# A change to a kernel

A Trainium2 kernel in raw Bass. Each change is traced through the code before it is run; then its result is given, and at the end why.

## The inputs

From the reference program:

~~~python
D_MODEL = 1024
BATCH = 1
SEQ = 512
DEPTH = 2
DEC_BATCH = 8
DEC_SEQ = 4
PAST_LEN = 256
PAGE_SIZE = 128
HEAD_DIM = 64
MIX_WIDTH = D_MODEL
N_GDN_HEADS = (MIX_WIDTH // 2) // HEAD_DIM
GDN_W = N_GDN_HEADS * HEAD_DIM
N_NSA_HEADS = (MIX_WIDTH - GDN_W) // HEAD_DIM
NSA_W = N_NSA_HEADS * HEAD_DIM
N_KV_HEADS = max(1, N_NSA_HEADS // 4)
GQA_GROUP = N_NSA_HEADS // N_KV_HEADS
KV_W = N_KV_HEADS * HEAD_DIM
CONV_W = 4
GDN_CHUNK = 64
CMP_BLOCK = 32
SEL_BLOCK = 64
TOP_K = 16
WINDOW = 512
NSA_QBLOCK = 64
WIN_QBLOCK = 128
D_FF = 4 * D_MODEL
ROPE_THETA = 10000.0
NORM_EPS = 1e-6
PROJ_WIDTHS = (3 * GDN_W, GDN_W, N_GDN_HEADS, N_GDN_HEADS, NSA_W, 6 * KV_W, 3 * N_NSA_HEADS)
D_PROJ = sum(PROJ_WIDTHS)
kernel_name = 'hymba_gdn_nsa_step'
_drawn_inputs = setup_inputs
def setup_inputs(seed: int = 0) -> dict:
    key = jax.random.key(seed)
    ks = jax.random.split(key, 24)
    f32 = jnp.float32
    n_pages = PAST_LEN // PAGE_SIZE
    n_pool = (DEC_BATCH * n_pages * 5) // 4
    win_buf = min(WINDOW, PAST_LEN)
    def nrm(k, shape, scale):
        return jax.random.normal(k, shape, f32) * scale
    page_table = jax.random.permutation(ks[3], n_pool)[:DEC_BATCH * n_pages].reshape(DEC_BATCH, n_pages).astype(jnp.int32)
    dt = jnp.exp(jax.random.uniform(ks[11], (DEPTH, N_GDN_HEADS), f32, math.log(1e-3), math.log(1e-1)))
    return {
        'x_prompt': nrm(ks[0], (BATCH, SEQ, D_MODEL), 1.0),
        'x_sample': nrm(ks[1], (DEC_BATCH, DEC_SEQ, D_MODEL), 1.0),
        'cache_kv': nrm(ks[2], (DEPTH, n_pool, N_KV_HEADS, PAGE_SIZE, 4, HEAD_DIM), 1.0),
        'page_table': page_table,
        'state_win': nrm(ks[4], (DEPTH, DEC_BATCH, win_buf, 2, N_KV_HEADS, HEAD_DIM), 1.0),
        'state_gdn': nrm(ks[5], (DEPTH, DEC_BATCH, N_GDN_HEADS, HEAD_DIM, HEAD_DIM), 0.1),
        'state_conv': nrm(ks[6], (DEPTH, DEC_BATCH, CONV_W - 1, 3 * GDN_W), 1.0),
        'norm_mix': 1.0 + nrm(ks[7], (DEPTH, D_MODEL), 0.02),
        'w_in': nrm(ks[8], (DEPTH, D_MODEL, D_PROJ), D_MODEL ** -0.5),
        'conv_w': nrm(ks[9], (DEPTH, CONV_W, 3 * GDN_W), CONV_W ** -0.5),
        'a_log': jnp.log(jax.random.uniform(ks[10], (DEPTH, N_GDN_HEADS), f32, 1.0, 16.0)),
        'dt_bias': dt + jnp.log(-jnp.expm1(-dt)),
        'gdn_norm': 1.0 + nrm(ks[12], (DEPTH, HEAD_DIM), 0.02),
        'cmp_pe_k': nrm(ks[13], (DEPTH, CMP_BLOCK, HEAD_DIM), 0.2),
        'cmp_w_k': nrm(ks[14], (DEPTH, CMP_BLOCK, HEAD_DIM, HEAD_DIM), (CMP_BLOCK * HEAD_DIM) ** -0.5),
        'cmp_pe_v': nrm(ks[15], (DEPTH, CMP_BLOCK, HEAD_DIM), 0.2),
        'cmp_w_v': nrm(ks[16], (DEPTH, CMP_BLOCK, HEAD_DIM, HEAD_DIM), (CMP_BLOCK * HEAD_DIM) ** -0.5),
        'w_out': nrm(ks[17], (DEPTH, MIX_WIDTH, D_MODEL), MIX_WIDTH ** -0.5),
        'norm_mlp': 1.0 + nrm(ks[18], (DEPTH, D_MODEL), 0.02),
        'w_up': nrm(ks[19], (DEPTH, D_MODEL, D_FF), D_MODEL ** -0.5),
        'w_down': nrm(ks[20], (DEPTH, D_FF, D_MODEL), D_FF ** -0.5),
        'norm_final': 1.0 + nrm(ks[21], (D_MODEL,), 0.02),
    }
def setup_inputs(seed=0):
    import zlib
    import numpy as np
    out = dict(_drawn_inputs(seed))
    spreads = {}
    factors = {}
    for name, (base, spread) in spreads.items():
        noise = np.random.default_rng([zlib.crc32(name.encode()), seed]).standard_normal(out[name].shape)
        drawn = base * np.exp(spread * noise) if base else spread * noise
        out[name] = jnp.asarray(drawn.astype(out[name].dtype))
    for name, factor in factors.items():
        out[name] = (out[name] * factor).astype(out[name].dtype)
    return out
~~~

## The kernel

This version passes the check below. Parts that the changes do not touch are left out, as marked.

~~~python
from contextlib import ExitStack
import numpy as np
import concourse.bass as bass
from concourse import mybir
F32 = mybir.dt.float32
F32R = mybir.dt.float32r
I32 = mybir.dt.int32
ALU = mybir.AluOpType
ACT = mybir.ActivationFunctionType
AX = mybir.AxisListType
P = 128
D = 1024
SEQ = 512
DEPTH = 2
NB = 8
NT = 4
NS = NB * NT
TOK = SEQ + NS
HALF = TOK // 2
PAST = 256
PAGE = 128
HD = 64
NH = 8
KVH = 2
GQA = NH // KVH
# ... lines 26 to 28 left out
CMP = 32
# ... lines 30 to 37 left out
N_POOL = NB * (PAST // PAGE) * 5 // 4
# ... lines 39 to 44 left out
D_PROJ = O_GATE + 3 * NH
assert SEQ // SEL <= TOP_K and PAST // SEL + 1 <= TOP_K
assert SEQ <= WINDOW and PAST + NT <= WINDOW
TT = SEQ // P
NCP = SEQ // CMP
# ... lines 50 to 55 stand in the diff
NGROUP = DFF // GROUP
BASE = 8
NPG = NB * (PAST // PAGE)
LEVELS = [16, 32, 64]
SCALE = HD ** -0.5
FRONT = 20
SMALLW = 2 * NH + 3 * NH
CONSTS = {}
def _consts():
# ... lines 65 to 67 left out
    t["ident"] = (k == i)
# ... lines 69 to 71 left out
    for name, c in (("p", CHUNK), ("s", NT)):
# ... lines 73 to 85 left out
    new = np.arange(NT)[None, :]
# ... lines 87 to 104 left out
    at, cols = 0, []
# ... lines 106 to 115 left out
        self.sem, self.n = sem, 0
    def on(self, instruction):
        instruction.then_inc(self.sem, 1)
        self.n += 1
        return self.n
def build(nc, A, O):
    ctx = ExitStack()
    with ctx:
        def sb(name, shape, dt=F32, into=ctx):
            return into.enter_context(nc.sbuf_tensor(name, shape, dt))
        def sb2(name, shape, into=ctx):
# ... lines 127 to 132 left out
        def S(name):
            if name not in signals:
                signals[name] = Signal(ctx.enter_context(nc.semaphore(name)))
            return signals[name]
        setup = ctx.enter_context(nc.semaphore("setup_loaded"))
        ps = ctx.enter_context(nc.psum_tensor("ps", [P, 8, 512], F32))
# ... lines 139 to 152 left out
        sig = sb("sig", [P, TT + 1, 4 * NH])
# ... lines 154 to 156 left out
        def C(name, rows=P, cols=None):
            at, n = CONSTS[name]
            return cst[0:rows, at:at + (cols or n)]
        def bc(ap, n):
            return ap.unsqueeze(2).to_broadcast([ap.shape[0], ap.shape[1], n])
        def mid(ap, n):
            return ap.unsqueeze(1).to_broadcast([ap.shape[0], n, ap.shape[1]])
        with ExitStack() as gdn_ctx:
# ... lines 165 to 182 left out
            u = sb("u", [P, NH, HD], into=gdn_ctx)
            with ExitStack() as prep_ctx:
                names = ["a", "b", "c", "d", "e", "f"]
                prep = {n: sb("prep_" + n, [P, 2, 4, P], into=prep_ctx) for n in names}
            with ExitStack() as conv_ctx:
                xs = sb("xs", [P, 12, NB, CONV - 1 + NT], into=conv_ctx)
                pre = sb("pre", [P, 3, TOK], into=conv_ctx)
                sq = sb("sq", [P, 4, TOK], into=conv_ctx)
                cmul = sb("cmul", [P, 12, NS], into=conv_ctx)
                r_a = sb("r_a", [P, 2, TOK], into=conv_ctx)
            with ExitStack() as sample_ctx:
                um = sb("um", [NS, NH, NB, HD], into=sample_ctx)
                xuT = sb("xuT", [P, 4, 2, NS], into=sample_ctx)
                sadd = qkm[:, (TT - 1) % 2].rearrange("p a b -> p (a b)").rearrange("p (a b d) -> p a b d", a=2, b=NB)
        with ExitStack() as nsa_ctx:
            past_keys = sb("past_keys", [P, KT * TOK], into=nsa_ctx)
            kselT, kwinT = (past_keys[:, NB * (PAST + NT) * i:NB * (PAST + NT) * (i + 1)].rearrange(
                "p (b t) -> p b t", b=NB) for i in range(2))
            nsaT = sb("nsaT", [P, 10, TOK], into=nsa_ctx)
            rows = sb("rows", [P, 2, 2, NB, 2, P], into=nsa_ctx)
            krows = rows[:, 0].rearrange("p s b g e -> p (s b g e)")
            kz = krows[:, 0:4 * SEQ].rearrange("p (s g n) -> p s g n", s=2, g=KVH)
            pc = krows[:, 4 * SEQ:5 * SEQ].rearrange("p (q h n) -> p q h n", q=TT, h=NH)
            pcT = krows[:, 5 * SEQ:6 * SEQ].rearrange("p (q n) -> p q n", q=TT)
# ... lines 207 to 224 stand in the diff
            scaled = h_flat[:, 2048:2048 + 6 * HD].rearrange("p (a s d) -> p a s d", a=2, s=3)
        with ExitStack() as mlp_ctx:
            mix_hi = sb("mix_hi", [P, KT, TOK], F32R, mlp_ctx)
            uT, uT_r = sb2("uT", [P, 8, TOK], mlp_ctx)
            u_hi = sb("u_hi", [P, 8, TOK], F32R, mlp_ctx)
            w_hi_mlp = sb("w_hi_mlp", [P, 4, KT * P], F32R, mlp_ctx)
        cmp_in = [h_flat[:, 0:(NCA + 1) * CMP],
                  wring[:, 0:2, :].rearrange("p a b -> p (a b)")[:, 0:(NCA + 1) * CMP]]
        def whole(pair, rows=P):
            return ps[0:rows, 2 * pair:2 * pair + 2, 0:HALF]
# ... lines 235 to 238 left out
        def tile_len(q):
            return P if q < TT else NS
        def cols(q):
            return slice(P * q, P * q + tile_len(q))
        def par(h):
            return slice(HD * (h % 2), HD * (h % 2) + HD)
# ... lines 245 to 252 left out
        def front_chunks(l):
# ... lines 254 to 268 left out
            for c, name in enumerate(("cmp_w_k", "cmp_w_v")):
                dst = wring[:, (14 + c) % NSLOT, :].rearrange("p (c e) -> p c e", c=CMP)
                src = A[name][l].rearrange("c d e -> d c e")
                out[14 + c] = [(dst[HD * g:HD * (g + 1)], src) for g in range(KVH)]
            for c in range(4):
# ... lines 274 to 276 left out
                for g in range(KVH):
                    rows = w_out[(NH + GQA * g) * HD:(NH + GQA * (g + 1)) * HD, n0:n1]
# ... lines 279 to 300 left out
        def high(n):
# ... lines 302 to 307 left out
            at = (n - first) % len(slots)
# ... lines 309 to 334 left out
        def mlp_split_high(act, m, i):
# ... lines 336 to 343 left out
            nc.scalar.activation(w_hi_mlp[i % 4], wslot(c)[:, :, col:col + P], ACT.Copy).then_inc(
# ... lines 345 to 373 left out
        def norm_scalar(act, use, sq_of, ring, between=()):
# ... lines 375 to 386 left out
        def norm_vector(v, use, g, out, high=None, between=()):
# ... lines 388 to 393 left out
            v.wait_ge(S("v_step").sem, S("v_step").n)
# ... lines 395 to 408 left out
        with nc.Fori(0, DEPTH) as l:
            with nc.Block() as block:
                @block.sync
                def _(sp):
# ... lines 413 to 417 left out
                    def load(c):
                        if c >= NSLOT:
                            sp.wait_ge(*used(c - NSLOT))
                        for dst, src in chunks[c]:
                            sp.dma_start(dst, src).then_inc(ld[c % NSLOT].sem, 16)
# ... lines 423 to 426 left out
                    sp.dma_start(O["win_past"][l], A["state_win"][l][:, NT:PAST]).then_inc(S("window_kept").sem, 16)
# ... lines 428 to 445 left out
                    for b in range(NB):
                        for kv in range(2):
                            sp.dma_start(rows[:, kv, 1, b], win[:, b][:, :, P * kv:P * (kv + 1)]).then_inc(
                                S("window_in").sem, 16)
                    for b in range(NB):
                        for pg in range(2):
# ... lines 452 to 454 left out
                            for g in range(KVH):
                                src = page[0, g]
                                cc = slice(HD * g, HD * (g + 1))
                                sp.dma_start(rows[:, :, 0, b, pg, cc], src[:, 2:4, :]).then_inc(S("pages_in").sem, 16)
                                sp.dma_start(cmp_rows[:, b, pg, :, cc], src[:, 0:2, :]).then_inc(S("pages_in").sem, 16)
# ... lines 460 to 462 left out
                    sp.dma_start(O["rows_T"][l], nsaT[:, 4:10, :]).then_inc(S("rows_stored").sem, 16)
# ... lines 464 to 466 left out
                    with sp.Fori(0, NGROUP) as m:
                        up = A["w_up"][l].rearrange("(k p) n -> p k n", p=P)
                        down = A["w_down"][l].rearrange("(m k p) n -> m p k n", p=P, k=8)[m]
                        for c in range(8):
                            if c < 4:
                                sp.wait_ge(S("res").sem, m * 8 + 2 * (c + 1))
                                src = up[:, :, bass.ds(m * GROUP + c * SLOT, SLOT)]
                            else:
                                sp.wait_ge(S("up").sem, m * 8 + 2 * (c - 3))
                                src = down[:, :, (c - 4) * SLOT:(c - 3) * SLOT]
                            sp.dma_start(wslot(c), src).then_inc(ld[c % NSLOT].sem, 16)
# ... lines 478 to 480 left out
                def _(t):
                    def mm(out, lhsT, rhs, start=True, stop=True):
                        return t.matmul(out, lhsT, rhs, start=start, stop=stop, skip_group_check=True)
# ... lines 484 to 508 left out
                    def head_spread(i, pair, src):
                        r = slice(32 * i, 32 * i + 32)
                        at, n = CONSTS["headspread"]
# ... lines 512 to 546 left out
                    def prepare(q):
# ... lines 548 to 560 left out
                        for hf in range(2):
                            b0 = 2 + 3 * hf
                            for h in range(4):
                                hh = 4 * hf + h
                                for s in range(2):
                                    at = 2 * P * s + P * (h // 2)
# ... lines 567 to 649 left out
                    def scan_w(n):
                        q, rows = chunk(n)
# ... lines 652 to 660 left out
                    def scan_state(n):
                        q, rows = chunk(n)
# ... lines 663 to 671 left out
                    def scan_output(n):
                        q, rows = chunk(n)
# ... lines 674 to 699 left out
                    for hp in range(4):
                        for h in (2 * hp, 2 * hp + 1):
                            t.wait_ge(S("um_odd" if h % 2 else "um_even").sem, h // 2 + 1)
                            x = mm(ps[par(h), 3 + hp, :], kdec[0:NS, TT % 2, h, :], um[:, h, :, :].rearrange("p b e -> p (b e)"))
# ... lines 704 to 716 left out
                    for i, n in enumerate(ROPED):
                        if i >= 4:
                            t.wait_ge(S("rope_sin").sem, i - 3)
                        for h in range(2):
                            x = mm(ps[:, 2 * (i % 4) + h, 0:HALF], C("rot"), nsaT[:, n, HALF * h:HALF * (h + 1)])
                        S("rot").on(x)
                    t.wait_ge(S("rope_sin").sem, len(ROPED))
                    for s in range(2):
                        for q in range(TT):
# ... lines 726 to 736 stand in the diff
                        if i % 2 == 0:
                            t.wait_ge(S("pages_in").sem, 16 * 64)
                        if i >= 2:
                            t.wait_ge(S("kpast_out").sem, i - 1)
                        bank = 6 + i % 2
                        if i % 2 == 0:
                            for pg in range(2):
                                t.transpose(ps[:, bank, P * pg:P * (pg + 1)], rows[:, 0, 0, b, pg, :], C("ident"))
                                x = t.transpose(ps[:, bank, P * (2 + pg):P * (3 + pg)], rows[:, 0, 1, b, pg, :], C("ident"))
                            S("kpast_turned").on(x)
                        else:
                            for s in range(2):
                                for pg in range(2):
                                    x = t.transpose(ps[:, bank, P * (2 * s + pg):P * (2 * s + pg + 1)],
                                                    cmp_rows[:, b, pg, s, :], C("ident"))
                            S("kpast_turned").on(x)
                    t.wait_ge(S("kpast_out").sem, 2 * NB)
                    t.wait_ge(S("cmp_in_ready").sem, 4)
                    t.wait_ge(S("v_copied").sem, 2)
                    for s in range(2):
                        t.wait_ge(ld[(14 + s) % NSLOT].sem, landed(14 + s))
                        w = wring[:, (14 + s) % NSLOT, :].rearrange("p (c e) -> p c e", c=CMP)
                        for g in range(KVH):
                            r = slice(HD * g, HD * (g + 1))
                            for c in range(CMP):
                                x = mm(ps[r, s, 0:NCA + 1], w[r, c, :],
                                       cmp_in[s][r, :].rearrange("p (n c) -> p n c", c=CMP)[:, :, c],
# ... lines 764 to 776 stand in the diff
                    for q in range(TT):
                        for j in range(GQA):
                            at = KVH * NCP * (GQA * q + j)
                            x = mm(ps[:, 6, at:at + KVH * NCP], nsaT[:, j, P * q:P * (q + 1)],
                                   ckz.rearrange("p g n -> p (g n)"))
                    S("compressed_tensor").on(x)
                    def scores(uu):
                        q, h = divmod(uu, NH)
                        if uu == 0:
                            t.wait_ge(S("cv_out").sem, 1)
# ... lines 787 to 790 left out
                        for s in range(2):
                            x = mm(ps[:, 2 * (uu % 2) + s, 0:P * (q + 1)], nsaT[:, h % GQA, P * q:P * (q + 1)],
# ... lines 793 to 806 left out
                    def values_of(uu):
# ... lines 808 to 815 left out
                        for s in range(2):
                            t.wait_ge(S(f"pT_out{s}").sem, uu + 1)
                            for kt in range(q + 1):
                                mm(out[:, HD * s:HD * (s + 1)], attT[:, s, P * kt:P * (kt + 1)],
                                   vtp[:, s, kt, HD * g:HD * (g + 1)], start=(kt == 0), stop=(kt == q))
                        S("nsa").on(mm(out[:, 2 * HD:3 * HD], pcT[:, q, :], cvb[:, h, :]))
                    def outputs(q):
                        t.wait_ge(S("o_added").sem, NH * (q + 1))
                        t.wait_ge(S("pT_out0").sem, min(NH * (q + 1) + 1, UNITS))
                        for j in range(GQA):
                            x = t.transpose(ps[:, 4, P * j:P * (j + 1)],
                                            osum[:, q % 2, j, :, :].rearrange("p g d -> p (g d)"), C("ident"))
# ... lines 828 to 831 left out
                    for q in range(TT):
                        x = t.transpose(ps[:, 7, P * q:P * (q + 1)], pc[:, q].rearrange("p h n -> p (h n)"), C("ident"))
# ... lines 834 to 837 left out
                    t.wait_ge(S("o_scaled").sem, UNITS)
                    t.wait_ge(S("qs_ready").sem, 3)
                    t.wait_ge(S("knew_out").sem, 2)
                    for g in range(2):
                        for b4 in range(4):
# ... lines 843 to 870 stand in the diff
                        c, col, _ = tiles[n]
                        t.wait_ge(S("w_low").sem, n + 1)
                        if d >= 3:
                            t.wait_ge(S("res_added").sem, d - 2)
# ... lines 875 to 900 left out
                def _(act):
# ... lines 902 to 911 left out
                    for n in range(12):
                        src = out_of(n)
# ... lines 914 to 962 left out
                    def prepare(q):
                        n = tile_len(q)
                        def out(sem, name, hf, bank, wait):
                            act.wait_ge(S(wait).sem, S(sem).n + 1)
                            S(sem).on(A1(prep[name][0:n, hf, :, 0:n], heads4(ps[0:n, bank, :], n), ACT.Copy))
# ... lines 968 to 988 left out
                        for hf in range(2):
                            act.wait_ge(S("wu").sem, 2 * q + hf + 1)
                            S("wT_out").on(A1(wqT[:, 0, 2 * hf:2 * hf + 2, 0:n],
                                              ps[:, 4 + 3 * hf, 0:2 * P].rearrange("p (a i) -> p a i", a=2)[:, :, 0:n],
                                              ACT.Copy))
                    def scan_out(n):
                        act.wait_ge(S("oS").sem, n + 1)
                        S("oS_out").on(A1(mixT[:, 0:4, HD * n:HD * (n + 1)],
                                          ps[:, 1, 0:4 * HD].rearrange("p (a i) -> p a i", a=4), ACT.Copy))
# ... lines 998 to 1007 left out
                    for n in range(N_GDN, N_GDN + AHEAD):
                        split_high(act, n)
                    for n in range(N_GDN, N_TILES):
                        S("proj_out").on(A1(halves(nsaT[:, n - N_GDN, :]), out_of(n), ACT.Copy))
# ... lines 1012 to 1023 stand in the diff
                        for g in range(KVH):
                            r = slice(HD * g, HD * (g + 1))
                            S("kz_ready").on(A1(kz[r, s, g, :], nsaT[r, 6 + 2 * s, 0:SEQ], ACT.Copy))
                    act.wait_ge(S("compressed_vector").sem, 3)
                    S("compressed_scalar").on(A1(pc, pc, ACT.Exp, scale=SCALE))
                    def softmax(uu):
# ... lines 1030 to 1034 left out
                        for s in range(2):
                            S("p_exp").on(A1(att[:, z, s, 0:n], ps[:, 2 * z + s, 0:n], ACT.Exp,
                                             bias=stat[:, 8 * z + 2 + s:8 * z + 3 + s], scale=SCALE,
                                             accum_out=stat[:, 8 * z + 4 + s:8 * z + 5 + s]))
                    def turned(uu):
# ... lines 1040 to 1043 left out
                        S("pT_out0").on(A1(attT[:, 0, 0:n], ps[:, 4, 0:n], ACT.Copy))
                    def outputs(q):
                        act.wait_ge(S("o_turned").sem, q + 1)
                        S("o_out").on(A1(mixT[:, 4:8, cols(q)], heads4(ps[:, 4, :], P), ACT.Copy))
                    for what, i in SCHEDULE[:2]:
                        softmax(i)
                    act.wait_ge(S("compressed_tensor").sem, 2)
                    S("compressed_scalar").on(A1(pcT.rearrange("p q n -> p (q n)"), ps[:, 7, :], ACT.Copy))
                    for what, i in SCHEDULE[2:]:
                        if what != "v":
# ... lines 1054 to 1070 stand in the diff
                        split_high(act, n)
                    for k in range(KT):
                        S("mix_high").on(A1(mix_hi[:, k, :], mixT[:, k, :], ACT.Copy))
                    for n in range(N_TILES + AHEAD, N_TILES + AHEAD + 2):
                        split_high(act, n)
# ... lines 1076 to 1078 left out
                    def mlp_group(m, last):
                        for i in range(16):
# ... lines 1081 to 1084 left out
                            if 1 <= i < 9:
                                act.wait_ge(S("u_square").sem, m * 8 + i)
                                A1(u_hi[:, i - 1, :], uT[:, i - 1, :], ACT.Copy).then_inc(S("u_high").sem, 1)
# ... lines 1088 to 1091 left out
                def _(v):
                    def done(sem, instruction):
                        S(sem).on(instruction)
                        v.wait_ge(S(sem).sem, S(sem).n)
# ... lines 1096 to 1120 left out
                    done("v_step", v.tensor_tensor(gt2[:], tok_small[:, :, 0:NH], mid(dtb[:], TT + 1), ALU.add))
                    done("v_step", v.tensor_scalar(gt3[:], gt2[:], -1.0, None, ALU.mult))
# ... lines 1123 to 1129 left out
                    done("v_step", v.tensor_scalar(sig[:], sig[:], 1.0, None, ALU.add))
                    done("v_step", v.reciprocal(sig[:], sig[:]))
                    v.wait_ge(S("gates_act").sem, 5)
                    done("v_step", v.scalar_tensor_tensor(gt2[:], gt2[:], 0.0, gt3[:], ALU.max, ALU.add))
                    v.wait_ge(S("gates_act").sem, 2)
                    done("v_step", v.tensor_tensor(gtok[:], gt2[:], mid(alog[:], TT + 1), ALU.mult))
# ... lines 1136 to 1145 left out
                    def prepare(q):
# ... lines 1147 to 1149 left out
                        def bank(b):
# ... lines 1151 to 1174 left out
                            done("v_step", v.tensor_tensor(pr("d", hf), pr("b", hf), mid(C("upper", n, n), 4), ALU.mult))
# ... lines 1176 to 1197 left out
                        if q < TT:
                            for i in range(3):
                                for hf in range(2):
                                    v.wait_ge(S("X").sem, 2 * (3 * q + i) + hf + 1)
# ... lines 1202 to 1214 left out
                        done("v_step", v.tensor_tensor(
                            u[r].rearrange("p (a b) d -> p a b d", b=2), u0[r].rearrange("p (a b) d -> p a b d", b=2),
                            ps[r, 0:2, 0:4 * HD].rearrange("p b (a d) -> p a b d", a=4), ALU.subtract))
# ... lines 1218 to 1235 left out
                    done("v_step", v.tensor_tensor(u[0:NS], u0[0:NS], ps[0:NS, 1, :].rearrange("p (h d) -> p h d", h=NH),
                                                   ALU.subtract))
# ... lines 1238 to 1244 left out
                    for hp in range(4):
                        v.wait_ge(S("sdS").sem, hp + 1)
                        v.wait_ge(S("sadd_out").sem, hp + 1)
                        S("sdS_out").on(v.tensor_tensor(Ss[:, :, hp, :], ps[:, 3 + hp, :].rearrange("p (b e) -> p b e", b=NB),
                                                        sadd[:, hp % 2], ALU.add))
                    v.wait_ge(S("o_sum").sem, 1)
                    S("o_norm_vector").on(v.tensor_scalar(halves(qkv[:, 8, :]), whole(0), 1.0 / HD, EPS, ALU.mult, ALU.add))
# ... lines 1252 to 1255 left out
                    S("o_norm_vector").on(v.reciprocal(qkv[:, 8, :], qkv[:, 8, :]))
# ... lines 1257 to 1263 left out
                    for i, n in enumerate(ROPED):
# ... lines 1265 to 1267 left out
                        done("rope_sin", v.tensor_tensor(halves(rs[:]), whole(i % 4), halves(C("sin")), ALU.mult))
                        v.wait_ge(S("rope_cos").sem, i + 1)
                        S("rope_done").on(v.tensor_tensor(nsaT[:, n, :], nsaT[:, n, :], rs[:], ALU.add))
                    for i in range(2 * NB):
                        b, bank = i // 2, 6 + i % 2
# ... lines 1273 to 1279 stand in the diff
                                x = v.tensor_copy(cmp_in[s][:, SEQ + PAST * b:SEQ + PAST * (b + 1)],
                                                  ps[:, bank, PAST * s:PAST * (s + 1)])
                            S("kpast_out").on(x)
                    for s in range(2):
                        v.wait_ge(S("cmp").sem, s + 1)
                        done("v_step", v.tensor_copy(ckT[:, s, :], ps[:, s, 0:NCA + 1]))
                        S("ck_out").on(v.tensor_scalar(ckT[:, s, 0:NCA], ckT[:, s, 0:NCA], ckT[:, s, NCA:NCA + 1], None,
                                                       ALU.add))
                    v.wait_ge(S("ck_rot").sem, 1)
                    v.wait_ge(S("rope_done").sem, len(ROPED))
                    done("v_step", v.tensor_tensor(rs[:, 0:NCA], ps[:, 2, 0:NCA], C("sinc"), ALU.mult))
                    v.wait_ge(S("compressed_pool").sem, 2)
                    done("v_step", v.tensor_tensor(ckr[:], ckr[:], rs[:, 0:NCA], ALU.add))
                    v.wait_ge(S("compressed_pool").sem, 1)
                    for g in range(KVH):
                        r = slice(HD * g, HD * (g + 1))
                        x = v.tensor_copy(ckz[r, g, :], ckr[r, 0:NCP])
# ... lines 1297 to 1308 left out
                    done("v_step", v.tensor_tensor(pc, ps[:, 6, :].rearrange("p (q h n) -> p q h n", q=TT, h=NH), late,
                                                   ALU.add))
                    done("v_step", v.tensor_reduce(cstat, pc3, AX.X, ALU.max))
                    done("v_step", v.tensor_scalar(cstat, cstat, FLOOR, None, ALU.max))
# ... lines 1313 to 1315 left out
                        done("v_step", v.tensor_reduce(cstat, pc3, AX.X, ALU.add))
                        done("v_step", v.tensor_scalar(cstat, cstat, 1e-30, None, ALU.max))
# ... lines 1318 to 1324 left out
                    def maxima(uu):
# ... lines 1326 to 1328 left out
                        both = ps[:, 2 * z:2 * z + 2, :]
                        diag = both[:, :, P * q:P * (q + 1)]
                        done("v_step", v.tensor_tensor(diag, diag, mid(C("causal"), 2), ALU.add))
                        if uu >= 2:
                            v.wait_ge(S("p_exp").sem, 2 * (uu - 1))
                        done("v_step", v.tensor_reduce(stat[:, 8 * z:8 * z + 2], both[:, :, 0:n], AX.X, ALU.max))
                        S("p_max").on(v.tensor_scalar(stat[:, 8 * z + 2:8 * z + 4], stat[:, 8 * z:8 * z + 2], -SCALE, None,
                                                      ALU.mult))
                    def turned(uu):
# ... lines 1338 to 1341 left out
                        S("pT_out1").on(v.tensor_copy(attT[:, 1, 0:n], ps[:, 5, 0:n]))
                        (q, h), z = divmod(uu, NH), uu % 2
                        st = stat[:, 8 * z + 4:8 * z + 6]
                        v.wait_ge(S("p_exp").sem, 2 * (uu + 1))
                        done("v_step", v.tensor_scalar(st, st, 1e-30, None, ALU.max))
                        done("v_step", v.reciprocal(st, st))
                        S("r_ready").on(v.tensor_tensor(stat[:, 48 + 3 * z:50 + 3 * z], gates(q)[:, h, 1:3], st,
                                                        ALU.mult))
                    def scale(uu):
# ... lines 1351 to 1355 left out
                        S("o_scaled").on(v.tensor_tensor(
                            scaled[:, z], ps[:, 6 + z, 0:3 * HD].rearrange("p (s d) -> p s d", s=3),
                            bc(stat[:, 48 + 3 * z:51 + 3 * z], HD), ALU.mult))
                    done("v_step", v.memset(stat[:, 48:54], 1.0))
                    maxima(0)
                    maxima(1)
                    compressed_sums()
# ... lines 1363 to 1392 stand in the diff
                        src = ps[r, 7, 0:8 * 32].rearrange("p (b k j t) -> p k j b t", b=NB, k=KVH, j=GQA)[:, g]
                        S("nsa_mixed").on(v.tensor_copy(mixT[r, 4:8, SEQ:TOK].rearrange("p j (b t) -> p j b t", b=NB), src))
                    v.wait_ge(S("nsa_mixed").sem, 2)
                    for n in range(N_TILES, N_TILES + AHEAD):
# ... lines 1397 to 1400 left out
                    for d in range(KT):
# ... lines 1402 to 1404 left out
                        S("res_added").on(v.tensor_tensor(halves(xT[:, d, :]), whole(d % 3), halves(xT[:, d, :]), ALU.add))
                    v.wait_ge(S("res_added").sem, KT)
                    norm_vector(v, 1, gmlp, hT, mix_hi, [lambda e, i=i: mlp_split_low(e, 0, i) for i in range(AHEAD)])
                    def mlp_group(m, last):
                        for i in range(16):
# ... lines 1410 to 1418 left out
                            if i >= 8:
                                d = i - 8
                                v.wait_ge(S("res").sem, m * 8 + (KT + d + 1))
                                v.tensor_tensor(halves(xT[:, d, :]), whole(d % 4), halves(xT[:, d, :]),
                                                ALU.add).then_inc(S("res_added").sem, 1)
# ... lines 1424 to 1427 left out
                def _(g_):
                    g = g_
                    def done(sem, instruction):
                        S(sem).on(instruction)
                        g.wait_ge(S(sem).sem, S(sem).n)
# ... lines 1433 to 1448 left out
                    def prepare(q):
# ... lines 1450 to 1484 left out
                        if q < TT:
# ... lines 1486 to 1489 left out
                            for i, lev in enumerate(LEVELS[1:]):
                                for hf in range(2):
                                    g.wait_ge(S("X").sem, 2 * (3 * q + i) + hf + 1)
# ... lines 1493 to 1509 left out
                    for h in range(0, NH, 2):
                        S("um_even").on(g.tensor_tensor(um[:, h], mid(u[0:NS, h, :], NB), bc(C("seqof", NS), HD),
# ... lines 1512 to 1517 left out
                    for s in range(2):
                        S("cmp_in_ready").on(g.tensor_copy(cmp_in[s][:, 0:SEQ], nsaT[:, 4 + s, 0:SEQ]))
                        S("cmp_in_ready").on(g.tensor_copy(cmp_in[s][:, NCA * CMP:(NCA + 1) * CMP], pe[:, s, :]))
                    S("qs_ready").on(g.memset(qs[:], 0.0))
                    for i, n in enumerate(ROPED):
                        g.wait_ge(S("rot").sem, i + 1)
                        S("rope_cos").on(g.tensor_tensor(nsaT[:, n, :], nsaT[:, n, :], C("cos"), ALU.mult))
                    g.wait_ge(S("qs_ready").sem, 1)
                    g.wait_ge(S("rope_done").sem, len(ROPED))
                    for k in range(KVH):
# ... lines 1528 to 1542 stand in the diff
                        (q, h), z = divmod(uu, NH), uu % 2
                        out = osum[:, q % 2, h % GQA, h // GQA, :]
                        g.wait_ge(S("o_scaled").sem, uu + 1)
                        if q >= 2:
                            g.wait_ge(S("o_turned").sem, q - 1)
                        done("g_step", g.tensor_tensor(out, scaled[:, z, 0], scaled[:, z, 1], ALU.add))
                        S("o_added").on(g.tensor_tensor(out, out, scaled[:, z, 2], ALU.add))
                    for uu in range(UNITS):
                        add(uu)
            nums = sorted(x.sem.num for x in signals.values())
# ... lines 1553 to 1555 left out
            for x in signals.values():
# ... lines 1557 to 1572 left out
def kernel(x_prompt, x_sample, cache_kv, page_table, state_win, state_gdn, state_conv, norm_mix, w_in, conv_w,
# ... lines 1574 to 1580 left out
    L = DEPTH
# ... lines 1582 to 1605 left out
    A = {k: nc.dram_tensor("in_" + k, a.shape, mybir.dt.from_np(a.dtype), kind="ExternalInput").ap()
# ... lines 1607 to 1612 left out
    rows = o["rows_T"].reshape(L, KVH, HD, 6, TOK).transpose(0, 1, 4, 3, 2)
# ... lines 1614 to 1625 left out
~~~

## The check

Each version is built for the chip and then run in the instruction-level simulator with its race detector on. The run must end, and the outputs must be finite and agree with the reference within bounds. A version can fail by a data race, a semaphore race, a deadlock, NaN or inf, wrong values, a read of memory that it has not written, or a refusal by the build. The simulator fills memory that was never written with NaN and refuses most reads of bytes that still belong to an earlier tile.

## Change 1, to the kernel above

~~~diff
--- before.py
+++ after.py
@@ -50,6 +50,8 @@
 NCS = PAST // CMP
 assert (PAST + NT) // CMP == NCS
 NCA = NCP + NB * NCS
+SHORT = NT + NCS + NT
+SROW = 2 * PAST + SHORT
 SLOT = 256
 NSLOT = 4
 GROUP = 1024
@@ -207,18 +209,20 @@
             cvb = krows[:, 6 * SEQ:7 * SEQ].rearrange("p (h d) -> p h d", h=NH)
             cvrep = krows[:, 7 * SEQ:7 * SEQ + P]
             ckz = krows[:, 7 * SEQ + P:7 * SEQ + P + KVH * NCP].rearrange("p (g n) -> p g n", g=KVH)
+            vsrc = krows[:, 7 * SEQ + 3 * P:7 * SEQ + 4 * P].rearrange("p (b n) -> p b n", b=NB)
             cstat = krows[:, 7 * SEQ + 2 * P:7 * SEQ + 2 * P + TT * NH]
             values, values_r = sb2("values", [P, 2 * (TT + NB) * P], nsa_ctx)
             vtp = values[:, 0:2 * TT * P].rearrange("p (s q e) -> p s q e", s=2, q=TT)
-            vnew = values[0:NT, 2 * TT * P:].rearrange("p (s b e) -> p s b e", s=2, b=NB)
+            vshort = values[0:SHORT, 2 * TT * P:2 * TT * P + NB * P].rearrange("p (b e) -> p b e", b=NB)
             ckT = sb("ckT", [P, 2, NCA + 1], into=nsa_ctx)
             ckr = sb("ckr", [P, NCA], into=nsa_ctx)
-            cvs = sb("cvs", [NCS, NB, P], into=nsa_ctx)
             pe = sb("pe", [P, 2, CMP], into=nsa_ctx)
             qs = sb("qs", [P, NB, KVH, GQA, NT], into=nsa_ctx)
             stat = sb("stat", [P, 96], into=nsa_ctx)
+            sstat = sb("sstat", [P, 2, 48], into=nsa_ctx)
             cmp_rows = sb("cmp_rows", [P, NB, 2, 2, P], into=nsa_ctx)
             att = cmp_rows[:, 0:4].rearrange("p b g s e -> p (b g s e)").rearrange("p (a s n) -> p a s n", a=2, s=2)
+            satt = cmp_rows[:, 4:8].rearrange("p b g s e -> p (b g s e)").rearrange("p (a n) -> p a n", a=2)
             h_flat = hT[:, :, :].rearrange("p a b -> p (a b)")
             attT = h_flat[:, 0:1024].rearrange("p (s n) -> p s n", s=2)
             osum = h_flat[:, 1024:2048].rearrange("p (a j g d) -> p a j g d", a=2, j=GQA, g=KVH)
@@ -726,11 +730,6 @@
                             x = t.transpose(ps[:, s, P * q:P * (q + 1)], nsaT[:, 7 + 2 * s, P * q:P * (q + 1)],
                                             C("ident"))
                         S("v_turned").on(x)
-                    for s in range(2):
-                        for b in range(NB):
-                            x = t.transpose(ps[0:NT, 2 + 2 * s + b // 4, P * (b % 4):P * (b % 4 + 1)],
-                                            nsaT[:, 7 + 2 * s, SEQ + NT * b:SEQ + NT * (b + 1)], C("ident"))
-                        S("v_turned").on(x)
                     t.wait_ge(S("window_in").sem, 32 * NB)
                     for i in range(2 * NB):
                         b = i // 2
@@ -764,13 +763,12 @@
                                        start=(c == 0), stop=(c == CMP - 1))
                         S("cmp").on(x)
                     t.wait_ge(S("ck_out").sem, 2)
-                    t.wait_ge(S("v_copied").sem, 4)
                     S("ck_rot").on(mm(ps[:, 2, 0:NCA], C("rot"), ckT[:, 0, 0:NCA]))
                     t.wait_ge(S("compressed_pool").sem, 3)
                     t.transpose(ps[:, 3, 0:P], cvrep, C("ident"))
+                    t.wait_ge(S("vsrc_ready").sem, 3)
                     for b in range(NB):
-                        x = t.transpose(ps[0:NCS, 4 + b // 4, P * (b % 4):P * (b % 4 + 1)],
-                                        ckT[:, 1, NCP + NCS * b:NCP + NCS * (b + 1)], C("ident"))
+                        x = t.transpose(ps[0:SHORT, 4 + b // 4, P * (b % 4):P * (b % 4 + 1)], vsrc[:, b, :], C("ident"))
                     S("cv_turned").on(x)
                     t.wait_ge(S("compressed_vector").sem, 1)
                     t.wait_ge(S("rope_done").sem, len(ROPED))
@@ -843,28 +841,27 @@
                             b = 4 * g + b4
                             q32 = qs[:, b, :, :, :].rearrange("p a b c -> p (a b c)")
                             r = slice(32 * b4, 32 * b4 + 32)
-                            mm(ps[r, 0, 0:PAST + NT], q32, kselT[:, b, :])
-                            mm(ps[r, 1, 0:PAST + NT], q32, kwinT[:, b, :])
-                            mm(ps[r, 2, 0:NCS], q32, ckr[:, NCP + NCS * b:NCP + NCS * (b + 1)])
-                        S("ss").on(mm(ps[:, 3, 0:3 * NH], C("pick" + str(g), NS), sig[0:NS, TT, NH:4 * NH]))
-                        t.wait_ge(S("sp_ready").sem, 3 * (g + 1))
-                        for s in range(2):
-                            for i, (a, n) in enumerate(((0, P), (P, P), (PAST, NT))):
-                                t.transpose(ps[0:n, 4 + s, P * i:P * (i + 1)], att[:, 0, s, a:a + n], C("ident"))
-                        x = t.transpose(ps[0:NCS, 6, 0:P], att[:, 1, 0, 0:NCS], C("ident"))
-                        S("spT").on(x)
-                        t.wait_ge(S("spT_out").sem, 5 * (g + 1))
+                            mm(ps[r, 2 * g, 0:PAST + NT], q32, kselT[:, b, :])
+                            mm(ps[r, 2 * g, PAST + NT:PAST + NT + NCS], q32, ckr[:, NCP + NCS * b:NCP + NCS * (b + 1)])
+                            mm(ps[r, 2 * g + 1, 0:PAST + NT], q32, kwinT[:, b, :])
+                        S("ss").on(mm(ps[:, 2 * g, 320:320 + 3 * NH], C("pick" + str(g), NS), sig[0:NS, TT, NH:4 * NH]))
+                    for g in range(2):
+                        t.wait_ge(S("sp_ready").sem, g + 1)
+                        for i, at in enumerate((0, P, PAST + SHORT, PAST + SHORT + P)):
+                            t.transpose(ps[:, 4 + g, P * i:P * (i + 1)], satt[:, g, at:at + P], C("ident"))
+                        if g:
+                            t.wait_ge(S("spT_out").sem, 2)
+                        S("spT").on(t.transpose(ps[0:SHORT, 6, P * g:P * (g + 1)], satt[:, g, PAST:PAST + SHORT],
+                                                C("ident")))
+                    for g in range(2):
+                        t.wait_ge(S("spT_out").sem, 2 * (g + 1))
                         for b4 in range(4):
                             b = 4 * g + b4
-                            c = slice(32 * b4, 32 * b4 + 32)
                             out = ps[:, 7, 32 * b:32 * b + 32]
-                            mm(out, cvs[:, b, :], att[0:NCS, 1, 1, c], stop=False)
-                            for s in range(2):
-                                for pg in range(2):
-                                    v = rows[:, 1, s, b, pg, :]
-                                    mm(out, v, attT[:, s, P * pg + 32 * b4:P * pg + 32 * b4 + 32], start=False, stop=False)
-                                x = mm(out, vnew[:, s, b, :], attT[0:NT, s, 2 * P + 32 * b4:2 * P + 32 * b4 + 32],
-                                       start=False, stop=(s == 1))
+                            mm(out, vshort[:, b, :], pcT[0:SHORT, g, 32 * b4:32 * b4 + 32], stop=False)
+                            for i in range(4):
+                                x = mm(out, rows[:, 1, i // 2, b, i % 2, :],
+                                       attT[:, g, P * i + 32 * b4:P * i + 32 * b4 + 32], start=False, stop=(i == 3))
                         S("so_att").on(x)
                     for d in range(KT):
                         n = N_TILES + d
@@ -1012,12 +1009,8 @@
                     for s in range(2):
                         act.wait_ge(S("v_turned").sem, s + 1)
                         S("v_copied").on(A1(vtp[:, s].rearrange("p a b -> p (a b)"), ps[:, s, :], ACT.Copy))
-                    for s in range(2):
-                        act.wait_ge(S("v_turned").sem, s + 3)
-                        S("v_copied").on(A1(vnew[:, s].rearrange("p (a b) e -> p a (b e)", a=2),
-                                          ps[0:NT, 2 + 2 * s:4 + 2 * s, :], ACT.Copy))
                     act.wait_ge(S("cv_turned").sem, 1)
-                    S("cv_out").on(A1(cvs[:].rearrange("p (a b) e -> p a (b e)", a=2), ps[0:NCS, 4:6, :], ACT.Copy))
+                    S("cv_out").on(A1(vshort.rearrange("p (a b) e -> p a (b e)", a=2), ps[0:SHORT, 4:6, :], ACT.Copy))
                     act.wait_ge(S("compressed_pool").sem, 1)
                     act.wait_ge(S("rope_done").sem, len(ROPED))
                     for s in range(2):
@@ -1054,17 +1047,18 @@
                             {"s": softmax, "t": turned, "o": outputs}[what](i)
                     for g in range(2):
                         act.wait_ge(S("s_max").sem, g + 1)
-                        A1(att[:, 1, 0, 0:NCS], ps[:, 2, 0:NCS], ACT.Exp, bias=stat[:, 27:28], scale=SCALE,
-                           accum_out=stat[:, 30:31])
-                        for s in range(2):
-                            x = A1(att[:, 0, s, 0:PAST + NT], ps[:, s, 0:PAST + NT], ACT.Exp,
-                                   bias=stat[:, 28 + s:29 + s], scale=SCALE, accum_out=stat[:, 31 + s:32 + s])
+                        n = PAST + NT
+                        for i, (out, src) in enumerate((
+                                (satt[:, g, n:n + NCS], ps[:, 2 * g, n:n + NCS]),
+                                (satt[:, g, 0:n], ps[:, 2 * g, 0:n]),
+                                (satt[:, g, n + NCS:SROW], ps[:, 2 * g + 1, 0:n]))):
+                            x = A1(out, src, ACT.Exp, bias=sstat[:, g, 3 + i:4 + i], scale=SCALE,
+                                   accum_out=sstat[:, g, 6 + i:7 + i])
                         S("s_exp").on(x)
+                    for g in range(2):
                         act.wait_ge(S("spT").sem, g + 1)
-                        S("spT_out").on(A1(att[0:NCS, 1, 1, 0:P], ps[0:NCS, 6, 0:P], ACT.Copy))
-                        for s in range(2):
-                            S("spT_out").on(A1(attT[:, s, 0:2 * P], ps[:, 4 + s, 0:2 * P], ACT.Copy))
-                            S("spT_out").on(A1(attT[0:NT, s, 2 * P:3 * P], ps[0:NT, 4 + s, 2 * P:3 * P], ACT.Copy))
+                        S("spT_out").on(A1(attT[:, g, :], ps[:, 4 + g, :], ACT.Copy))
+                        S("spT_out").on(A1(pcT[0:SHORT, g, :], ps[0:SHORT, 6, P * g:P * (g + 1)], ACT.Copy))
                     act.wait_ge(S("rows_stored").sem, 16)
                     act.wait_ge(S("nsa_mixed").sem, 2)
                     for n in range(N_TILES, N_TILES + AHEAD):
@@ -1273,7 +1267,7 @@
                         if i % 2 == 0:
                             v.wait_ge(S("kpast_turned").sem, i + 1)
                             v.tensor_copy(kselT[:, b, 0:PAST], ps[:, bank, 0:PAST])
-                            S("kpast_out").on(v.tensor_copy(kwinT[:, b, 0:PAST], ps[:, bank, PAST:2 * PAST]))
+                            S("kpast_out").on(v.tensor_copy(kwinT[:, b, NT:NT + PAST], ps[:, bank, PAST:2 * PAST]))
                         else:
                             v.wait_ge(S("kpast_turned").sem, i + 1)
                             for s in range(2):
@@ -1363,30 +1357,32 @@
                     for what, i in SCHEDULE[2:]:
                         if what != "o":
                             {"s": maxima, "t": turned, "v": scale}[what](i)
+                    n = PAST + NT
                     for g in range(2):
                         v.wait_ge(S("ss").sem, g + 1)
-                        both = ps[:, 0:2, :]
-                        new = both[:, :, PAST:PAST + NT]
-                        if g:
-                            v.wait_ge(S("sp_ready").sem, 3 * g)
-                        done("v_step", v.tensor_tensor(new, new, mid(C("newneg"), 2), ALU.add))
-                        v.tensor_reduce(stat[:, 24:25], ps[:, 2, 0:NCS], AX.X, ALU.max)
-                        done("v_step", v.tensor_reduce(stat[:, 25:27], both[:, :, 0:PAST + NT], AX.X, ALU.max))
-                        done("s_max", v.tensor_scalar(stat[:, 27:30], stat[:, 24:27], -SCALE, None, ALU.mult))
-                        done("v_step", v.tensor_tensor(stat[:, 64:64 + 3 * NH].rearrange("p (h r) -> p h r", r=3),
-                                                       ps[:, 3, 0:3 * NH].rearrange("p (h r) -> p h r", r=3),
+                        for bank, at in ((2 * g, PAST), (2 * g + 1, 0)):
+                            new = ps[:, bank, at:at + NT]
+                            x = v.tensor_tensor(new, new, C("newneg"), ALU.add)
+                        done("v_step", x)
+                        for i, src in enumerate((ps[:, 2 * g, n:n + NCS], ps[:, 2 * g, 0:n], ps[:, 2 * g + 1, 0:n])):
+                            x = v.tensor_reduce(sstat[:, g, i:i + 1], src, AX.X, ALU.max)
+                        done("v_step", x)
+                        S("s_max").on(v.tensor_scalar(sstat[:, g, 3:6], sstat[:, g, 0:3], -SCALE, None, ALU.mult))
+                        own = sstat[:, g, 16:16 + 3 * NH]
+                        done("v_step", v.tensor_tensor(own.rearrange("p (h r) -> p h r", r=3),
+                                                       ps[:, 2 * g, 320:320 + 3 * NH].rearrange("p (h r) -> p h r", r=3),
                                                        bc(C("rowhead"), 3), ALU.mult))
-                        done("v_step", v.tensor_reduce(stat[:, 33:36], stat[:, 64:64 + 3 * NH].rearrange(
-                            "p (h r) -> p r h", r=3), AX.X, ALU.add))
+                        done("v_step", v.tensor_reduce(sstat[:, g, 9:12], own.rearrange("p (h r) -> p r h", r=3), AX.X,
+                                                       ALU.add))
+                    for g in range(2):
                         v.wait_ge(S("s_exp").sem, g + 1)
-                        done("v_step", v.tensor_scalar(stat[:, 30:33], stat[:, 30:33], 1e-30, None, ALU.max))
-                        done("v_step", v.reciprocal(stat[:, 36:39], stat[:, 30:33]))
-                        done("v_step", v.tensor_tensor(stat[:, 36:39], stat[:, 36:39], stat[:, 33:36], ALU.mult))
-                        S("sp_ready").on(v.tensor_scalar(att[:, 1, 0, 0:NCS], att[:, 1, 0, 0:NCS], stat[:, 36:37], None,
-                                                         ALU.mult))
-                        for s in range(2):
-                            S("sp_ready").on(v.tensor_scalar(att[:, 0, s, 0:PAST + NT], att[:, 0, s, 0:PAST + NT],
-                                                             stat[:, 37 + s:38 + s], None, ALU.mult))
+                        r = sstat[:, g, 6:9]
+                        done("v_step", v.tensor_scalar(r, r, 1e-30, None, ALU.max))
+                        done("v_step", v.reciprocal(r, r))
+                        done("v_step", v.tensor_tensor(r, r, sstat[:, g, 9:12], ALU.mult))
+                        for i, part in enumerate((satt[:, g, n:n + NCS], satt[:, g, 0:n], satt[:, g, n + NCS:SROW])):
+                            x = v.tensor_scalar(part, part, sstat[:, g, 6 + i:7 + i], None, ALU.mult)
+                        S("sp_ready").on(x)
                     v.wait_ge(S("so_att").sem, 2)
                     for g in range(KVH):
                         r = slice(HD * g, HD * (g + 1))
@@ -1528,15 +1524,20 @@
                         r = slice(HD * k, HD * (k + 1))
                         done("qs_ready", g.tensor_copy(qs[r, :, k, :, :], nsaT[r, 0:4, SEQ:TOK].rearrange(
                             "p j (b t) -> p b j t", b=NB)))
-                    for n, kT in ((6, kselT), (8, kwinT)):
-                        S("knew_out").on(g.tensor_copy(kT[:, :, PAST:PAST + NT],
+                    for n, kT, at in ((6, kselT, PAST), (8, kwinT, 0)):
+                        S("knew_out").on(g.tensor_copy(kT[:, :, at:at + NT],
                                                        nsaT[:, n, SEQ:TOK].rearrange("p (b t) -> p b t", b=NB)))
                     g.wait_ge(S("kpast_turned").sem, 2 * NB)
                     g.memset(ckz, 0.0)
+                    for n, at in ((7, 0), (9, NT + NCS)):
+                        S("vsrc_ready").on(g.tensor_copy(vsrc[:, :, at:at + NT],
+                                                         nsaT[:, n, SEQ:TOK].rearrange("p (b t) -> p b t", b=NB)))
                     S("compressed_pool").on(g.memset(kz, 0.0))
                     g.wait_ge(S("ck_out").sem, 1)
                     S("compressed_pool").on(g.tensor_tensor(ckr[:], ckT[:, 0, 0:NCA], C("cosc"), ALU.mult))
                     g.wait_ge(S("ck_out").sem, 2)
+                    S("vsrc_ready").on(g.tensor_copy(vsrc[:, :, NT:NT + NCS],
+                                                     ckT[:, 1, NCP:NCA].rearrange("p (b n) -> p b n", b=NB)))
                     S("compressed_pool").on(g.tensor_copy(cvrep.rearrange("p (h n) -> p h n", h=NH),
                                                       mid(ckT[:, 1, 0:NCP], NH)))
                     def add(uu):
~~~

### Trace

1. The diff in order.
 - Constants: SHORT = 4+8+4 = 16, SROW = 528.
 - Buffers: `vsrc` in krows 3968:4096; `vshort` in `values` 1024:2048, rows 0:16; `cvs` and `vnew` go; `sstat` [128,2,48] is new; `satt` covers cmp_rows[:,4:8].
 - Tensor, first part: the v_turned transposes for the samples go, and so does the `v_copied` >= 4 wait; new transposes of `vsrc` go to banks 4 and 5.
 - Tensor, sample part: scores go to banks 2g and 2g+1, gates to bank 2g at 320; transposes go to 4+g and 6, outputs to 7.
 - Scalar: `vshort` copy, exps into `satt`, copies into `attT` and `pcT`.
 - Vector: kwinT past moves to 4:260; the statistics and scaling are split into two loops.
 - Pool: new window keys go to 0:4; three `vsrc_ready` copies.

2. Space and views. krows holds 2*8*2*128 = 4096 floats. `cvrep` is 3584:3712, `ckz` 3712:3744, `cstat` 3840:3872, `vsrc` 3968:4096 = 8*16, so these are disjoint. `satt` is 2048 floats as 2 x 1024, and 528 fits. `values` has 3072 columns. `sstat` adds 384 bytes and `cvs` releases 4096, so space shrinks. `pe`, `qs`, `stat` and `cmp_rows` move down, which changes their overlay on the GDN buffers. The Sync waits before their loads are among lines left out, so that is not decidable here.

3. Does key order agree with value order? Selected scores occupy 0:260 (past, new), compressed 260:268, window 268:528 with new first. `kwinT` has new at 0:4 and past at 4:260, in both the Vector and the Pool line. satt 256:272 is therefore new selected, eight compressed, new window. `vsrc` gets nsaT[7] at 0:4, ckT at 4:12, nsaT[9] at 12:16. The order is identical. The long transposes start at 0, 128, 272 and 400; `rows[:, 1, i // 2, b, i % 2, :]` gives pages for i = 0, 1 and window for i = 2, 3. These match. The causal addition hits column 256 of bank 2g and 0 of bank 2g+1, which are the new keys.

4. Who fills `vsrc`, and is its old content finished? Its bytes are rows[:,0,1,7,1], read by a transpose at i = 14. Pool first runs `g.wait_ge(S("kpast_turned").sem, 2 * NB)`, 16, after that read. nsaT[9] comes from Scalar. Tensor transposed that same tensor for `v_turned` before raising kpast_turned to 16, so the ordering passes on to Pool. The third copy follows `ck_out` >= 2, after both bias additions; ckT 16:80 is 8*8. Tensor waits for `vsrc_ready` 3, so every column of [128,16] is written.

5. Removed `v_copied` >= 4. It kept banks 2 to 5 from being overwritten during the sample copies, and those copies are gone. The previous users of banks 2 to 5 are rope products; Tensor waits for `rope_sin` len(ROPED). Banks 0 and 1 retain the >= 2 wait. Lines 787 to 790 are left out, so a hidden waiter cannot be judged. `cv_out` on Scalar follows both vtp copies and carries [16,2,512] into `vshort`.

6. Sample scores, g = 0: bank 0 gets 0:260, 260:268 and 320:344; bank 1 gets 0:260. g = 1 uses banks 2 and 3. Does a later start destroy earlier scores? The Trainium skill's PSUM page says the first matmul of a group clears written bits and not data, and each of these is one matmul, so nothing is lost. Widths stay below 512. Entry follows `o_scaled` >= UNITS, so banks 0 to 3, 6 and 7 are free, as are `attT` and `pcT`.

7. Progress. Tensor raises `ss` to 1 and 2 without a sample wait. Vector raises `s_max` to 1, 2; Scalar raises `s_exp` to 1, 2; Vector raises `sp_ready` to 1, 2. Tensor g = 0 raises `spT` to 1; Scalar raises `spT_out` to 2; Tensor g = 1 passes `wait_ge(..., 2)` before writing bank 6 again, then `spT` is 2 and `spT_out` 4. The output loop waits for 2 and 4. There is no cycle. All counts come from single engines.

8. Vector and Scalar share `sstat`. Maxima are 0:3, biases 3:6, sums 6:9, gate sums 9:12, `own` 16:40. After `s_max`, Scalar reads 3:6 and writes 6:9 while Vector writes 16:40 and 9:12: disjoint bytes. Vector touches 6:9 only after `s_exp`. In-place steps are separated by `done`. Order compressed, selected, window is the same in sums, gates and parts. The maxima's reduction outputs are [128,1].

9. Do both engines visit one PSUM bank? `S("s_max").on(...)` releases Scalar, which reads bank 2g at 260:268 and then 0:260. Vector next reads `ps[:, 2 * g, 320:320 + 3 * NH]`, also bank 2g, with nothing between them. The old code kept gates in bank 3, away from the exps in 0 to 2. The Trainium skill's PSUM page says two engines reading one bank and quadrant together raise a collision on the chip, read against read included. This can be a real overlap in time. By bytes it is two reads of disjoint columns with no write, so it is a conflict only if the check's detector works by bank for reads too, which the printed lines do not establish.

10. Tensor transposes and outputs. Bank 4's last earlier reader is Scalar's `outputs`, ahead of its exps; bank 5's is Vector's `turned`, ahead of sp_ready. Both finish before Tensor writes. `attT[:, g, :]` is 512 wide and max index is 384+96+32 = 512. `pcT` g slots are separate, 16 rows by 128. Output columns 32*b in bank 7 are closed groups issued one after another: a short matmul starts, four follow, i = 3 stops. The first uses rows 0:16 in both operands, all written. Vector reads bank 7 after `so_att` 2.

11. After the sample part, the output projection reuses banks 0 to 5; `spT_out` 4 implies that every exp, gate read and copy is finished. `mix_hi` and later MLP buffers lie over past_keys, nsaT and rows and are written after `nsa_mixed` 2, behind the last matmul.

12. Weighing. Indices, layouts and semaphore counts close. The riskiest new access is the gate read in bank 2g beside Scalar's exp. For the check it closes as a byte race because `A1(out, src, ACT.Exp, ...)` and the Vector gate line both only read PSUM, but the bank rule leaves a substantial doubt. A pass is the forecast, with a PSUM bank conflict as the main alternative.

Verdict before the run: it passes the check (chance of passing: 64 in 100).

### Result

The version failed with a data race.

~~~text
PsumBankConflict: PSUM bank conflict (core 0): Activation READ(ps) and the earlier DVE READ(ps) both use PSUM bank 0, partitions 0-31, and nothing orders them: the earlier instruction is DVE instruction #637 and engine Activation is only synchronized with DVE instructions through #636.
Prior Instruction I-9557 : DVE TensorTensor out=[dt.float32@sstat_set+16:[[96, 128], [1, 24]]] in=[dt.float32@ps_set+320:[[4096, 128], [1, 24]], dt.float32@cst_set+3652:[[3676, 128], [1, 8], [0, 3]]] op=AluOpType.mult  update:S[v_step]++1
Current Instruction I-7834 : ACT Activation wait:S[s_max]>=1 out=[dt.float32@cmp_rows_set+2308:[[4096, 128], [1, 8]], dt.float32@sstat_set+6:[[96, 128], [1, 1]]] in=[dt.float32@ps_set+260:[[4096, 128], [1, 8]], dt.float32@sstat_set+3:[[96, 128], [1, 1]], 0.125, 0] func=ActivationFunctionType.Exp 
~~~

## Trying a fix

Step 9 found this fault. The prior instruction, DVE TensorTensor I-9557, is the gate product reading `ps` at 320. Activation I-7834 reads 260, also bank 0, after `s_max` >= 1, which covers DVE only through #636. The product must finish before that signal.

~~~diff
--- before.py
+++ after.py
@@ -1368,9 +1368,9 @@
                             x = v.tensor_reduce(sstat[:, g, i:i + 1], src, AX.X, ALU.max)
                         done("v_step", x)
-                        S("s_max").on(v.tensor_scalar(sstat[:, g, 3:6], sstat[:, g, 0:3], -SCALE, None, ALU.mult))
                         own = sstat[:, g, 16:16 + 3 * NH]
                         done("v_step", v.tensor_tensor(own.rearrange("p (h r) -> p h r", r=3),
                                                        ps[:, 2 * g, 320:320 + 3 * NH].rearrange("p (h r) -> p h r", r=3),
                                                        bc(C("rowhead"), 3), ALU.mult))
+                        S("s_max").on(v.tensor_scalar(sstat[:, g, 3:6], sstat[:, g, 0:3], -SCALE, None, ALU.mult))
                         done("v_step", v.tensor_reduce(sstat[:, g, 9:12], own.rearrange("p (h r) -> p r h", r=3), AX.X,
                                                        ALU.add))
~~~

`done` completes the gate product before Vector raises `s_max`, so Scalar enters banks 2g and 2g+1 after Vector's last read there, for both g. The later gate reduction reads only `sstat`. Counts, bytes and space are unchanged, and the gate product waits for nothing from Scalar, so no cycle arises. While Scalar handles g = 0, Vector uses banks 2 and 3. The remaining risk is a second fault hidden behind this one, perhaps from shifted buffers under left-out lines; a pass is still likely. Chance of passing: 86 in 100.

The patched version passed the check.

The pass confirms that raising `s_max` after the gate product orders the two reads of bank 2g, for both g. It does not show how a chip behaves, since the patched version was not run on one. The patch cures the fault and keeps the packing into bank 2g. It gives up the chance for Scalar's exps of one g to overlap that g's gate product. Another place to mend is the packing itself: gates in a bank that Scalar's exps do not read, as bank 3 was in the old code, would also keep the two engines apart; that was not tried.

## Why change 1 failed

The deciding rule, from the Trainium skill's PSUM page, is that two engines may not use one bank and partition quadrant unordered, even for reads. Before the change, gates in bank 3 made the early `s_max` harmless.

A chip would be at risk (not run): that page reports an error status and mostly wrong data for colliding ScalarE and VectorE reads. Whether these short reads overlap depends on timing.

The trace in hindsight. Step 9 found the exact pair and quoted the rule, "read against read included". It then allowed that the detector might work by bytes, and step 12 closed the place with "both only read PSUM". The check as stated names a data race without saying how PSUM reads are judged, but the skill page counts reads against reads, so nothing printed supported closing the pair as harmless. The signal order was enough to decide it.

Step 8's claim of disjoint `sstat` bytes holds but does not touch the bank. Step 11's statement that `spT_out` 4 implies every exp and gate read is finished is right, but it says nothing about their order against each other, which the patched version supplies.

To carry over. When a change packs operands that had separate PSUM banks into one, list every access of each engine to that bank and check that a wait orders each pair of accesses from different engines that share a partition quadrant, reads included. A semaphore that is to order such a pair must be raised after the first access is done.
